# Uniform row-wise loads after the first three batches, and a last row tile finished in quarters and stored in halves

A Trainium2 kernel in Tile, reviewed for correctness before it was run.

## The reference

~~~python
import numpy as np
def setup_inputs():
    batch, seq_len, vocab = 8, 1024, 8192
    logits = np.random.randn(batch, seq_len, vocab).astype(np.float32)
    labels = np.random.randint(0, vocab, (batch, seq_len)).astype(np.int32)
    return {
        "logits": logits,
        "labels": labels,
    }
def reference(logits: np.ndarray, labels: np.ndarray) -> np.ndarray:
    logits_max = np.max(logits, axis=-1, keepdims=True)
    exp_logits = np.exp(logits - logits_max)
    softmax = exp_logits / np.sum(exp_logits, axis=-1, keepdims=True)
    batch, seq_len, vocab = logits.shape
    one_hot = np.zeros_like(logits)
    batch_idx = np.arange(batch)[:, None]
    seq_idx = np.arange(seq_len)[None, :]
    one_hot[batch_idx, seq_idx, labels] = 1.0
    return (softmax - one_hot).astype(np.float32)
import numpy as _np_drawn
_drawn = setup_inputs
def setup_inputs():
    _np_drawn.random.seed(115843249)
    return _drawn()
~~~

## The kernel before

This version passed the check below.

~~~python
from contextlib import ExitStack
import concourse.bass as bass
import concourse.tile as tile
from concourse import mybir
from concourse._compat import with_exitstack
P = 128
G = 2
SLOTS = 3
LOADS = "sstrrwwwwwwwwwwwwwwwwwwwwwrrrrrr"
STORES = "rrrrrrrrrrrrrrrrrrrrrrrrrrrrrrrr"
@with_exitstack
def kernel_body(
    ctx: ExitStack,
    tc: tile.TileContext,
    logits: bass.AP,
    labels: bass.AP,
    out: bass.AP,
):
    nc = tc.nc
    fp32 = mybir.dt.float32
    i32 = mybir.dt.int32
    i16 = mybir.dt.int16
    Act = mybir.ActivationFunctionType
    Alu = mybir.AluOpType
    x_nv = logits.flatten_outer_dims()
    o_nv = out.flatten_outer_dims()
    N, V = x_nv.shape
    T = N // P
    B = T // G
    lab_bp = labels.rearrange("a b -> (a b)").rearrange("(b q) -> b q", q=G * P)
    x_b = x_nv.rearrange("(b p j) v -> b p j v", p=P, j=G)
    o_b = o_nv.rearrange("(b p j) v -> b p j v", p=P, j=G)
    const = ctx.enter_context(tc.tile_pool(name="const", bufs=1))
    psum = ctx.enter_context(tc.tile_pool(name="psum", bufs=1, space=bass.MemoryType.PSUM))
    X = const.tile([P, SLOTS, G, V], fp32)
    lab_raw = const.tile([B, G * P], labels.dtype)
    lab_f = const.tile([B, G, P], fp32)
    ident = const.tile([B, B], fp32)
    lab = const.tile([P, G, B], fp32)
    m, s, r = (const.tile([P, T], fp32, name=n) for n in ("m", "s", "r"))
    iota = psum.tile([P, V], i16)
    lab_ps = iota[:].bitcast(fp32)[:, :T].rearrange("p (j b) -> p j b", j=G)
    with tc.tile_critical():
        sem = tc.alloc_semaphore
        got = [[sem(f"got{i}{q}") for q in range(2)] for i in range(SLOTS)]
        put = [[sem(f"put{i}{q}") for q in range(2)] for i in range(SLOTS)]
        lab_got, dve, act, pe, pool = (sem(n) for n in ("lab_got", "dve", "act", "pe", "pool"))
        count = {}
        def run(engine, waits, counter, method, **operands):
            waits = list(dict.fromkeys(waits))
            for w in waits[:-1]:
                engine.wait_ge(*w)
            instruction = getattr(engine, method)(**operands)
            for w in waits[-1:]:
                instruction._wait_ge(*w)
            step = 16 if method == "dma_start" else 1
            instruction.then_inc(counter, step)
            count[counter.name] = count.get(counter.name, 0) + step
            return counter, count[counter.name]
        w_raw = run(nc.scalar, [], lab_got, "dma_start", out=lab_raw[:], in_=lab_bp)
        w = run(nc.gpsimd, [], pool, "memset", ap=ident[:], constant=0.0)
        w_ident = run(
            nc.gpsimd, [w], pool, "affine_select",
            out=ident[:], in_=ident[:], compare_op=Alu.not_equal, fill=1.0,
            base=0, pattern=[[-1, B]], channel_multiplier=1,
        )
        made = X[:, SLOTS - 1, G - 1, :].bitcast(i16)[:, :V]
        w_made = run(
            nc.gpsimd, [], pool, "iota", out=made, pattern=[[1, V]], base=0, channel_multiplier=0
        )
        step = mybir.dt.size(labels.dtype) // 4
        lab32 = lab_raw[:].bitcast(i32).rearrange("b (p j s) -> b j p s", j=G, s=step)
        w_lab = run(nc.vector, [w_raw], dve, "tensor_copy", out=lab_f[:], in_=lab32[:, :, :, 0])
        for j in range(G):
            w = run(
                nc.tensor, [w_ident, w_lab], pe, "transpose",
                out=lab_ps[:, j, :], in_=lab_f[:, j, :], identity=ident[:],
            )
        w_turned = run(nc.vector, [w], dve, "tensor_copy", out=lab[:], in_=lab_ps)
        w_iota = run(
            nc.vector, [w_turned, w_made], dve, "tensor_scalar",
            out=iota[:].bitcast(i32), in0=made.bitcast(i32), scalar1=0, scalar2=None, op0=Alu.bitwise_or,
        )
        every, rows = slice(0, P), slice(0, G)
        one = [slice(j, j + 1) for j in range(G)]
        halves = [slice(i, P, 2) for i in range(2)]
        PIECES = {
            "r": [(every, js) for js in one],
            "s": [(ps, js) for js in one for ps in halves],
            "t": [(ps, one[0]) for ps in halves] + [(every, js) for js in one[1:]],
            "w": [(every, rows)],
        }
        def meets(a, b):
            sets = [[set(range(*d.indices(n))) for d, n in zip(p, (P, G))] for p in (a, b)]
            return all(x & y for x, y in zip(*sets))
        loaded, stored, finished = {}, {}, []
        last_made = [((every, slice(G - 1, G)), w_iota)]
        def load(b):
            loaded[b] = []
            before = stored.get(b - SLOTS, last_made if b == SLOTS - 1 else [])
            for piece in PIECES[LOADS[b]]:
                ps, js = piece
                free = [w for other, w in before if meets(piece, other)]
                queue = nc.scalar if ps == halves[1] else nc.sync
                w = run(
                    queue, free, got[b % SLOTS][js.start], "dma_start",
                    out=X[ps, b % SLOTS, js, :], in_=x_b[b, ps, js, :],
                )
                loaded[b].append((piece, w))
        def store(t):
            b, j = divmod(t, G)
            stored.setdefault(b, [])
            for q, piece in enumerate(PIECES[STORES[b]]):
                ps, js = piece
                if js.stop != j + 1:
                    continue
                w = run(
                    nc.scalar, [finished[t]], put[b % SLOTS][q], "dma_start",
                    out=o_b[b, ps, js, :], in_=X[ps, b % SLOTS, js, :],
                )
                stored[b].append((piece, w))
        def row(t):
            return X[:, t // G % SLOTS, t % G, :]
        def row_max(t):
            b, j = divmod(t, G)
            arrived = {w[0].name: w for piece, w in loaded[b] if meets(piece, (every, one[j]))}
            return run(
                nc.vector, arrived.values(), dve, "tensor_reduce",
                out=m[:, t : t + 1], in_=row(t), axis=mybir.AxisListType.X, op=Alu.max, negate=True,
            )
        for b in range(SLOTS):
            load(b)
        w_max = row_max(0)
        for t in range(T):
            x = row(t)
            label = lab[:, t % G, t // G : t // G + 1]
            w = run(
                nc.scalar, [w_max], act, "activation",
                out=x, in_=x, func=Act.Exp, bias=m[:, t : t + 1], scale=1.0, accum_out=s[:, t : t + 1],
            )
            w_sum = run(nc.vector, [w], dve, "reciprocal", out=r[:, t : t + 1], in_=s[:, t : t + 1])
            if t + 1 < T:
                if (t + 1) % G == 0 and (t + 1) // G >= SLOTS:
                    load((t + 1) // G)
                w_max = row_max(t + 1)
            if t > 0:
                store(t - 1)
            n = 1 if t + 1 < T else 2
            cols = [slice(i * V // n, (i + 1) * V // n) for i in range(n)]
            scaled = [
                run(
                    nc.scalar, [w_sum], act, "activation",
                    out=x[:, c], in_=x[:, c], func=Act.Copy, bias=0.0, scale=r[:, t : t + 1],
                )
                for c in cols
            ]
            for c, w in zip(cols, scaled):
                w = run(
                    nc.vector, [w], dve, "scalar_tensor_tensor",
                    out=x[:, c], in0=iota[:, c], scalar=label, in1=x[:, c],
                    op0=Alu.is_equal, op1=Alu.subtract, reverse1=True,
                )
            finished.append(w)
        store(T - 1)
        for b in range(B - SLOTS, B):
            for _, w in stored[b]:
                nc.scalar.wait_ge(*w)
_INS = ['logits', 'labels']
_OUTS = [((8, 1024, 8192), 'float32')]
def kernel(**inputs):
    import numpy as _np
    import concourse.bacc as _bacc
    import concourse.tile as _tile
    from concourse import mybir as _mybir
    from concourse.bass_utils import run_bass_kernel_spmd as _run
    nc = _bacc.Bacc("TRN2", target_bir_lowering=False, num_devices=1)
    arrays, args = {}, []
    for name in _INS:
        a = _np.ascontiguousarray(inputs[name])
        if a.dtype.kind in "iu":
            a = a.astype(_np.int64)
        arrays[f"in_{name}_dram"] = a
        args.append(nc.dram_tensor(f"in_{name}_dram", a.shape, _mybir.dt.from_np(a.dtype), kind="ExternalInput").ap())
    for i, (shape, dtype) in enumerate(_OUTS):
        dt = _mybir.dt.from_np(_np.dtype(dtype))
        args.append(nc.dram_tensor(f"out_{i}_dram", shape, dt, kind="ExternalOutput").ap())
    with _tile.TileContext(nc) as tc:
        kernel_body(tc, *args)
    r = _run(nc, [arrays], core_ids=[0])
    got = tuple(r.results[0][f"out_{i}_dram"] for i in range(len(_OUTS)))
    return got[0]
~~~

## The change

The kernel computes softmax minus one-hot for 8192 rows, two rows per partition in each batch, with three SBUF slots used in rotation. The change makes every load after the first three a pair of row loads, so that each row can be refilled as soon as its own store has ended. It also cuts the last row tile's scaling and label subtraction into four column pieces and stores that tile as two half-row DMAs. The first half then leaves the chip while the second is still being computed, which shortens the tail.

~~~diff
--- before.py
+++ after.py
@@ -5,10 +5,10 @@
 from concourse._compat import with_exitstack
 P = 128
 G = 2
 SLOTS = 3
-LOADS = "sstrrwwwwwwwwwwwwwwwwwwwwwrrrrrr"
-STORES = "rrrrrrrrrrrrrrrrrrrrrrrrrrrrrrrr"
+LOADS = "sst" + "r" * 29
+LAST = 4
 @with_exitstack
 def kernel_body(
     ctx: ExitStack,
     tc: tile.TileContext,
@@ -106,20 +106,16 @@
                     queue, free, got[b % SLOTS][js.start], "dma_start",
                     out=X[ps, b % SLOTS, js, :], in_=x_b[b, ps, js, :],
                 )
                 loaded[b].append((piece, w))
-        def store(t):
+        def store(t, done, c=slice(0, V)):
             b, j = divmod(t, G)
-            stored.setdefault(b, [])
-            for q, piece in enumerate(PIECES[STORES[b]]):
-                ps, js = piece
-                if js.stop != j + 1:
-                    continue
-                w = run(
-                    nc.scalar, [finished[t]], put[b % SLOTS][q], "dma_start",
-                    out=o_b[b, ps, js, :], in_=X[ps, b % SLOTS, js, :],
-                )
-                stored[b].append((piece, w))
+            piece = (every, one[j])
+            w = run(
+                nc.scalar, [done], put[b % SLOTS][j], "dma_start",
+                out=o_b[b, :, j, c], in_=X[:, b % SLOTS, j, c],
+            )
+            stored.setdefault(b, []).append((piece, w))
         def row(t):
             return X[:, t // G % SLOTS, t % G, :]
         def row_max(t):
             b, j = divmod(t, G)
@@ -143,26 +139,30 @@
                 if (t + 1) % G == 0 and (t + 1) // G >= SLOTS:
                     load((t + 1) // G)
                 w_max = row_max(t + 1)
             if t > 0:
-                store(t - 1)
-            n = 1 if t + 1 < T else 2
+                store(t - 1, finished[t - 1])
+            n = 1 if t + 1 < T else LAST
             cols = [slice(i * V // n, (i + 1) * V // n) for i in range(n)]
             scaled = [
                 run(
                     nc.scalar, [w_sum], act, "activation",
                     out=x[:, c], in_=x[:, c], func=Act.Copy, bias=0.0, scale=r[:, t : t + 1],
                 )
                 for c in cols
             ]
-            for c, w in zip(cols, scaled):
-                w = run(
+            done = [
+                run(
                     nc.vector, [w], dve, "scalar_tensor_tensor",
                     out=x[:, c], in0=iota[:, c], scalar=label, in1=x[:, c],
                     op0=Alu.is_equal, op1=Alu.subtract, reverse1=True,
                 )
-            finished.append(w)
-        store(T - 1)
+                for c, w in zip(cols, scaled)
+            ]
+            finished.append(done[-1])
+        half = V // 2
+        store(T - 1, done[LAST // 2 - 1], slice(0, half))
+        store(T - 1, done[LAST - 1], slice(half, V))
         for b in range(B - SLOTS, B):
             for _, w in stored[b]:
                 nc.scalar.wait_ge(*w)
 _INS = ['logits', 'labels']
~~~

## The check

The check is the build for the chip, then a run in the instruction-level simulator with its race detector on. The run must end, and the outputs must be finite and agree with the reference within bounds. The ways it can end:

A. it passes
B. a data race: two accesses to the same memory (SBUF, PSUM or DRAM) that nothing orders, a PSUM bank conflict among them
C. a semaphore race: a wait that different increments can meet, or an increment or clear that is not ordered with a wait and can change what the wait sees
D. deadlock or hang: instructions wait on each other for ever, whether the build finds the cycle, the simulator stops, or the run times out
E. NaN or inf turns up in an output or on the way
F. wrong values: finite, but they differ from the reference by more than the check allows
G. a read of memory that was never written or still holds another tile's data, or an access out of bounds
H. the build refuses the kernel: no space, an operand or instruction that the hardware rules do not allow, or a check of the builder such as low-precision accumulation
I. the chip stops the program with an error

## The review, before the run

Sizes: T = 64 row tiles, B = 32 batches. `LOADS = "sst" + "r" * 29` has 32 letters, one per batch. X takes 192 KiB per partition and no allocation changes.

**Loads.** An "r" batch issues (every, row 0) and (every, row 1) on sync, into `got[b % SLOTS][0]` and `got[b % SLOTS][1]`. Each waits through `meets` for the store of the same row in batch b-3. `load(b)` is written at t = 2b-1, when stores up to t = 2b-3 are recorded, so both entries exist. The old string already used "r" for batches 3, 4 and 26 to 31. Safe.

**got counts.** The "s" batches put two DMAs on one semaphore, one from sync and one from scalar. `arrived = {w[0].name: w ...}` keeps only the last value, so `row_max` waits for the full 32. Batch 2 reaches 32 on `got[2][0]` and 16 on `got[2][1]`. Later loads add 16, ordered after that wait through exp, scaling, subtraction and store. Safe.

**Deadlock.** DVE runs `reciprocal(t)`, `row_max(t+1)`, then the subtraction for t. `row_max(2b)` needs store 2b-6 and `row_max(2b+1)` needs store 2b-5, whose DVE work lies several tiles earlier. Scalar issues `store(t-1)` after exp(t), and that store needs only the subtraction for t-1. No cycle.

**Last tile, data.** The four pieces are 2048 columns each. `done[LAST // 2 - 1]` is `done[1]`. Its cumulative `dve` value covers pieces 0 and 1, which are exactly columns 0 to 4095. While that DMA reads, ACT and DVE touch only columns from 4096 up. The second store waits for `done[3]`. The DRAM halves are disjoint. Only DVE reads `iota` in PSUM. Safe.

**Indexing and numerics.** `o_b[b, :, j, c]` and `X[:, b % SLOTS, j, c]` are both [128, columns]. Row order and arithmetic are unchanged. `finished.append(done[-1])` is the handle of the last piece, as before, for every t.

**Least trusted: the put semaphore of the last tile.** Both final stores run with b = 31, j = 1, so both increment `put[1][1]`. Batches 1, 4, ..., 28 make ten earlier increments, to 160. `run` returns 176 for the first half and 192 for the second, and both are appended to `stored[31]`. The closing loop waits on every entry:

`for _, w in stored[b]: nc.scalar.wait_ge(*w)`

It therefore emits `wait_ge(put11, 176)` and then `wait_ge(put11, 192)`. The second store is issued before either wait, and it waits only on `done[3]`, never on the first store. Both DMAs can be in flight when the wait for 176 runs. Either one's 16 increments, or a mixture, can satisfy it.

Both come from the scalar queue, but that does not order their completions. The Trainium skill's page "DMA: Bandwidth & Descriptors" says completion is not FIFO per issuing engine, and asks for one semaphore per transfer in flight.

Elsewhere the kernel avoids this. Rows 0 and 1 of a slot have separate `put` semaphores although scalar issues both. Where loads share a semaphore, the intermediate value is dropped before waiting. The closing loop has no such filter.

The output would still be right, because 192 needs both DMAs. The ambiguous wait itself is what a semaphore race check reports. The kernel escapes only if the detector treats DMAs of one queue as ordered. The cure is a separate semaphore for the second half, or a wait on 192 only.

Chances: A 0.27, B 0.03, C 0.65, D 0.01, E 0.005, F 0.01, G 0.005, H 0.015, I 0.005.

Forecast: C

## The result

The version failed with a semaphore race.

~~~text
SemaphoreRace: Activation (I-552) waits for semaphore $109 put11 >= 176, which can be met by Activation (I-544) (incremented it to 176) and also by Activation (I-545) (incremented it to 192): on hardware the wait may pass after either.
~~~

## The repair

A later version passed the same check. Against the failing version:

~~~diff
--- before.py
+++ after.py
@@ -163,7 +163,8 @@
         store(T - 1, done[LAST // 2 - 1], slice(0, half))
         store(T - 1, done[LAST - 1], slice(half, V))
         for b in range(B - SLOTS, B):
-            for _, w in stored[b]:
+            last = {w[0].name: w for _, w in stored[b]}
+            for w in last.values():
                 nc.scalar.wait_ge(*w)
 _INS = ['logits', 'labels']
 _OUTS = [((8, 1024, 8192), 'float32')]
~~~

## Why

The fault lies in two places that meet. The new tail stores the last row tile with two calls of `store(T - 1, ...)`. The unchanged closing loop waits on every recorded value:

`for _, w in stored[b]:`
`    nc.scalar.wait_ge(*w)`

With T = 64, both calls have t = 63, so `divmod(t, G)` gives b = 31 and j = 1. Both DMAs therefore increment `put[b % SLOTS][j]`, which is `put[1][1]`, named put11.

Batches 1, 4, ..., 28 use the same slot, and each stored row 1 once. That is ten increments of 16, or 160. `run` keeps a running total in program order, so it returns 176 for the first half and 192 for the second. Both handles go into `stored[31]`.

The order on the scalar queue is: first half store, second half store, then the closing waits. The second store waits only for `done[LAST - 1]`, a DVE value. Nothing makes it wait for the first store to complete. When the wait for 176 is reached, two DMAs may be in flight on a counter that stands at 160, and either can supply the 16 that the wait asks for. The tool's message says just this: the wait `put11 >= 176` can be met by I-544 and also by I-545.

No other code waits for 176 on put11. The last load that waits on this semaphore is that of batch 31, and it waits for batch 28's value, 160. That value is unambiguous, because the stores of batch 31 come after that load's data has been computed on.

In the version before the change, each row of a batch had one store with a semaphore of its own, so each closing wait named a value that a single DMA could bring about. Splitting a row's store broke that property without touching the loop that relied on it.

The repair builds `last = {w[0].name: w for _, w in stored[b]}`. Later entries overwrite earlier ones of the same semaphore, so for batch 31 only 192 remains for put11. That value needs the increments of both halves, whichever lands first, so the wait has one meaning. This is the same filter that `row_max` already applied in `arrived` to split loads.

It is a cure and not a way of hiding the report. The ambiguous wait is gone, and the wait that remains covers both transfers. For batches 29 and 30 the filter changes nothing, since each semaphore occurs there once.

The repaired version keeps the new `LOADS` string, `LAST = 4`, the four column pieces, the two half stores and their shared semaphore, and it passed. None of those is a fault alone. Giving the second half its own semaphore should also remove the race (not run).

The message credits I-544 with the step to 176 and I-545 with the step to 192. The evidence does not show what the output would have been.

## On a chip

On a chip the wait for 176 could pass early, because the Trainium skill's page "DMA: Bandwidth & Descriptors" says that completion is not FIFO per issuing engine and that two DMAs sharing a semaphore can fill each other's count. In this kernel that should do no harm, since by the code the next wait on the same queue asks for 192, which needs both stores, and nothing between the two waits reuses the data. No chip run is shown.

## The review in hindsight

The review named the fault, the semaphore and both values before the run. The deciding step was to evaluate `put[b % SLOTS][j]` for the two final stores, count ten earlier increments to 160, and then ask what orders the second store after the first: "it waits only on `done[3]`, never on the first store."

It also compared the closing loop with `arrived` in `row_max`, where the intermediate value is dropped. Of its two proposed cures, "a wait on 192 only" is what the repair does.

It kept the output, which it expected to be right, apart from the ambiguous wait and forecast the race. The doubt it left open, that the detector might treat DMAs of one queue as ordered, is answered by the message: both increments came from Activation and were still reported.

## What to carry to other kernels

When a transfer is split into several DMAs, list the semaphore and the value each one gets, then find every wait that uses those values. If two DMAs on one semaphore can be in flight together, wait only for the total that needs every DMA that may be in flight on it, or give each its own semaphore. Issue from the same queue does not order their completions. Loops that wait on "every recorded handle" deserve a second look whenever the number of handles per semaphore grows, even when the final wait makes the result right.
